# A change to a kernel

A Trainium2 kernel in raw Bass. Each change is traced through the code before it is run; then its result is given, and at the end why.

## The inputs

From the reference program:

~~~python
D_MODEL = 1024
BATCH = 1
SEQ = 2048
DEPTH = 1
D_MIX = D_MODEL
D_LRU = D_MIX // 2
D_HY = D_MIX - D_LRU
LRU_HEADS = 8
LRU_HEAD_DIM = D_LRU // LRU_HEADS
LRU_CONV = 4
LRU_C = 8.0
HY_ORDER = 2
HY_CONV = 3
HY_BANDS = 16
HY_EMB = 2 * HY_BANDS + 1
HY_FFN = 64
HY_FAST_DECAY_PCT = 0.3
HY_SLOW_DECAY_PCT = 1.5
HY_DECAY_TARGET = 1e-2
D_IN = 2 * D_LRU + (HY_ORDER + 1) * D_HY
N_GROUPS = 4
EXPERTS_PER_GROUP = 8
N_EXPERTS = N_GROUPS * EXPERTS_PER_GROUP
TOP_K = 2
D_EXPERT = D_MODEL // 2
MOE_BLOCK = 128
EPS = 1e-6
kernel_name = "hybrid_lru_hyena_hmoe_encoder"
~~~

The reference program's inputs, by name, type and shape:

~~~text
x: float32 [1, 2048, 1024]
norm_mix_g: float32 [1, 1024]
w_in: float32 [1, 1024, 2560]
lru_conv_w: float32 [1, 4, 512]
lru_conv_b: float32 [1, 512]
lru_wr_f: float32 [1, 8, 64, 64]
lru_br_f: float32 [1, 512]
lru_wi_f: float32 [1, 8, 64, 64]
lru_bi_f: float32 [1, 512]
lru_lambda_f: float32 [1, 512]
lru_wr_b: float32 [1, 8, 64, 64]
lru_br_b: float32 [1, 512]
lru_wi_b: float32 [1, 8, 64, 64]
lru_bi_b: float32 [1, 512]
lru_lambda_b: float32 [1, 512]
hy_conv_w: float32 [1, 3, 1536]
hy_conv_b: float32 [1, 1536]
hy_filt_w1: float32 [1, 33, 64]
hy_filt_b1: float32 [1, 64]
hy_filt_freq1: float32 [1, 64]
hy_filt_w2: float32 [1, 64, 64]
hy_filt_b2: float32 [1, 64]
hy_filt_freq2: float32 [1, 64]
hy_filt_w3: float32 [1, 64, 2048]
hy_skip: float32 [1, 2, 512]
grp_norm_lru_g: float32 [1, 512]
grp_norm_hy_g: float32 [1, 512]
w_out: float32 [1, 1024, 1024]
norm_ffn_g: float32 [1, 1024]
router_group_w: float32 [1, 1024, 4]
router_group_b: float32 [1, 4]
router_expert_w: float32 [1, 1024, 32]
router_expert_b: float32 [1, 32]
exp_w1: float32 [1, 32, 1024, 512]
exp_w3: float32 [1, 32, 1024, 512]
exp_w2: float32 [1, 32, 512, 1024]
norm_final_g: float32 [1024]
~~~

## The kernel

This version passes the check below. Parts that the changes do not touch are left out, as marked.

~~~python
import math
from contextlib import ExitStack
import numpy as np
import concourse.bass as bass
from concourse import mybir
from concourse.bass import ds
P = 128
SEQ, D = 2048, 1024
CH = 512
KC = D // P
CT = CH // P
NCHUNK = SEQ // 512
EPS = 1e-6
N = 2 * SEQ
R = 64
N1, N2 = P, N // P
HALF = N1 // 2
PAIRS = N2 // 2
NT = 16
N_GROUPS, PER_GROUP = 4, 8
N_EXP = N_GROUPS * PER_GROUP
D_EXP = 512
N_BLOCKS = SEQ * 2 // P + N_EXP
LEAD = 2
N_SLOTS = (LEAD + N_BLOCKS) * P
IDX_COLS = LEAD + N_BLOCKS + 2
F32, F16, I32 = mybir.dt.float32, mybir.dt.float16, mybir.dt.int32
# ... lines 28 to 31 left out
    def __init__(self, eng, sem, base=0):
        self.eng, self.sem, self.base, self.n = eng, sem, base, 0
# ... lines 34 to 37 left out
BASE = 16
# ... lines 39 to 55 left out
def in_place(nc, ctx, name, shape):
    offset = -(-nc.sbuf_base // 32) * 32
    low = ctx.enter_context(nc.sbuf_tensor(f"{name}_lo", shape, F32R))
    return low, nc.alloc_sbuf_tensor_at(f"{name}_raw", shape, F32, offset=offset)
def norm_and_filters(nc, dram, h_hi, h_lo, X, invn, ident, kst_out, marks):
    GROUPS = 4
# ... lines 62 to 65 left out
    with ExitStack() as ctx:
        sb = lambda name, shape, dt=F32: ctx.enter_context(nc.sbuf_tensor(name, shape, dt))
        sem = PhaseSemaphores(nc, ctx)
        feats_in, vec_in, w2_in, gain_in, ident_in, f_in = (sem(n, 0) for n in ("feats_in", "vec_in", "w2_in", "gain_in", "ident_in", "f_in"))
        x_in, dec_in = [sem(f"x_in{g}", 0) for g in range(GROUPS)], [sem(f"dec_in{s}", 0) for s in range(4)]
# ... lines 71 to 84 left out
        gain = sb("gain", [P, D])
# ... lines 86 to 97 left out
        pair = lambda name: ctx.enter_context(nc.psum_tensor(name, [P, 2, CH], F32))
        pk, pa = [pair("fk0"), pair("fk1")], [pair("fp0"), pair("fp1")]
        flat = [pk[n // 2][:, n % 2, :] for n in range(4)]
        junk = pa[1].rearrange("p a n -> p (a n)")
        per = NT // GROUPS
        FIRST = 6
        order = [*range(1, N2), 0]
# ... lines 105 to 157 left out
        def _(pe):
# ... lines 159 to 177 left out
            def generate(j):
                if j >= 2:
                    pe.wait_ge(k_ready, j - 1)
                for o in range(2):
                    for h in range(2):
                        rows, out = slice(R * h, R * h + R), slice(R * (h ^ o), R * (h ^ o) + R)
# ... lines 184 to 216 left out
        def _(act):
            for g in range(GROUPS):
                act.dma_start(X[:, g * per:(g + 1) * per, :], x_t[:, g * per:(g + 1) * per, :]).then_inc(x_in[g], 16)
            def square(first, last):
                for i in range(first, last):
                    if i % per == 0:
                        act.wait_ge(x_in[i // per], 16)
                    if i:
                        act.wait_ge(squares, i)
                    act.activation(junk, X[:, i, :], ACT.Square, accum_out=ssq[:, i:i + 1]).then_inc(squares, 1)
            def root(n):
# ... lines 228 to 330 left out
Q_CONV_W, Q_CONV_B, Q_BR, Q_BI, Q_LAM = 0, 4, (5, 7), (6, 8), (9, 10)
Q_HW, Q_HB, Q_GA, N_Q = 11, 20, 23, 25
Q_EXP = (25, 26)
def project_and_lru(nc, dram, h_hi, h_lo, invn, ident, ps, kst_out, marks):
    with ExitStack() as ctx:
        sb = lambda name, shape, dt=F32: ctx.enter_context(nc.sbuf_tensor(name, shape, dt))
        sem = PhaseSemaphores(nc, ctx)
# ... lines 338 to 341 left out
        exp_ready, tanh_ready, sqrt_ready, scanned, y_ready, y_out = (
# ... lines 343 to 358 left out
        I, Q = [spread_out.rearrange("p b l g n -> p (b l g n)"), hc[:, 1, :]], tst.rearrange("p t n -> p (t n)")
# ... lines 360 to 378 left out
        after = lambda f, n=3: 4 * f + n + 1
# ... lines 380 to 387 left out
        marks.update(weighed=weighed, xraw=xraw, WG=WG, fs=fs, mm_done=mm_done, evac=evac, tr_evac=tr_evac, xc_ready=xc_ready, sa_out=sa_out,
                     gates_done=after(gate_place[CT - 1] + 3), projected=after(place["g", CT - 1]),
                     last_chunk=lambda n: after(place["g", CT - 1], n))
        block = yield
        @block.sync
        def _(sp):
# ... lines 394 to 401 left out
            def store_y(c):
                sp.wait_ge(y_ready, c + 1)
                sp.dma_start(dram["YT"][:, :, c, :].rearrange("t p n -> p t n"), Q.rearrange("p (t n) -> p t n", n=P)).then_inc(y_out, 16)
            rows = [("lru_conv_w", Q_CONV_W), ("lru_conv_b", Q_CONV_B), ("lru_br_f", 5), ("lru_bi_f", 6),
# ... lines 406 to 449 left out
        def _(pe):
            def project(j):
                f, s = place[TILES[j]], j % 2
                pe.wait_ge(w_low, j + 1)
                for n in range(NCHUNK):
                    at_least(pe, evac, after(f - 1, n))
                    out = pj[n].rearrange("p (t q) -> p t q", q=P)
                    for k in range(KC):
                        cols = slice(k * P, k * P + P)
                        hi, lo = h_hi[:, 4 * n:4 * n + 4, cols], h_lo[:, 4 * n:4 * n + 4, cols]
# ... lines 460 to 475 left out
            def gate_quarters(c):
                pe.wait_ge(xc_ready, c + 1)
                pe.wait_ge(wg_in, 16 * 8 * (c + 1))
                for kind in range(2):
                    for n in range(NCHUNK):
# ... lines 481 to 483 left out
                        for d in range(2):
                            for h in range(2):
                                rows, out = halves[h], halves[h ^ d]
# ... lines 487 to 519 left out
        def _(act):
# ... lines 521 to 556 left out
            def decay(c, d):
# ... lines 558 to 567 left out
                act.activation(T[d], T[d], ACT.Tanh, scale=col_of(Q_LAM[d], c, d)).then_inc(tanh_ready, 1)
# ... lines 569 to 586 left out
            act.activation(sp8[:, 0, :], sp8[:, 0, :], ACT.Exp, scale=-1.0).then_inc(lam_exp, 1)
# ... lines 588 to 631 left out
        def _(dve):
            step = Steps(dve, steps)
            col = lambda q, c: PT[:, q, c:c + 1]
            def low(j):
                dve.wait_ge(w_high, j + 1)
                dve.tensor_tensor(w_lo[:, j % 2], raw_tile(j), w_hi[:, j % 2].bitcast(F32), ALU.subtract).then_inc(w_low, 1)
# ... lines 638 to 676 left out
            def gate_result(c):
                by_row = lambda a: a.rearrange("p (n q) -> p n q", n=HALF)
                for n in range(NCHUNK):
                    rows = slice(n * HALF // NCHUNK, (n + 1) * HALF // NCHUNK)
# ... lines 681 to 690 left out
            dve.memset(hraw[:, :, 1 + SEQ:], 0.0).then_inc(cleared, 1)
# ... lines 692 to 743 left out
def conv(nc, dram, h_at, ps, kst_out, marks):
    with ExitStack() as ctx:
        sb = lambda name, shape, dt=F32: ctx.enter_context(nc.sbuf_tensor(name, shape, dt))
        sem = PhaseSemaphores(nc, ctx)
# ... lines 748 to 756 left out
        next_phase = yield sem
        K = 1024
        at = lambda name, shape, offset, dt=F32: nc.alloc_sbuf_tensor_at(name, shape, dt, offset=offset)
# ... lines 760 to 858 left out
        def _(pe):
# ... lines 860 to 883 left out
            def inverse(n):
# ... lines 885 to 936 left out
        def _(act):
            def signal(n):
                for r in range(2):
# ... lines 940 to 942 left out
                    act.activation(zs[:, n % 2, r, :], pz[:, r, :], ACT.Copy).then_inc(zs_ready, 1)
            def result(n):
# ... lines 945 to 947 left out
                act.activation(qo[:, n % 2], pq[:, :, :], ACT.Copy).then_inc(q_evac, 1)
            def high(k):
                if k % 2 == 0:
                    act.wait_ge(wo_in[k // 2], 16)
                act.activation(w_hi[:, k, :], w_raw[:, k, :], ACT.Copy, scale=gAB[:, k // 4, k % 4:k % 4 + 1]).then_inc(w_high, 1)
# ... lines 953 to 962 left out
            for l in range(NT):
# ... lines 964 to 967 left out
                act.activation(spread_out[:, c % 3, l % 2 * 2, :], (pz, *pk)[l % 3][:, 0, :], ACT.Copy).then_inc(a_act, 1)
# ... lines 969 to 982 left out
        def _(dve):
# ... lines 984 to 1000 left out
            def low(k):
                dve.wait_ge(w_high, k + 1)
                dve.scalar_tensor_tensor(out=w_lo[:, k, :], in0=w_raw[:, k, :], scalar=gAB[:, k // 4, k % 4:k % 4 + 1], in1=w_hi[:, k, :].bitcast(F32),
                                         op0=ALU.mult, op1=ALU.subtract).then_inc(w_low, 1)
# ... lines 1005 to 1038 left out
    B, Inv = np.zeros((HALF, 2, N2, 2, N2)), np.zeros((HALF, 2, N2, 2, N2))
# ... lines 1040 to 1072 left out
def output_projection(nc, dram, ident, marks):
    NL = N_GROUPS + N_EXP
    with ExitStack() as ctx:
        sb = lambda name, shape, dt=F32: ctx.enter_context(nc.sbuf_tensor(name, shape, dt))
        sem = PhaseSemaphores(nc, ctx)
        stage_in, gate_in = [sem(f"stage5_in{s}", 0) for s in range(3)], [sem(f"gate5_in{s}", 0) for s in range(2)]
        y_in, x_in = [sem(f"y_in{s}", 0) for s in range(4)], [sem(f"x5_in{s}", 0) for s in range(2)]
# ... lines 1080 to 1089 left out
        LG, tables, next_phase = yield sem
# ... lines 1091 to 1093 left out
        X2 = sb("X2", [P, 4, D])
        rw, both = sb("rw", [P, KC, R]), sb("both", [P, NL])
        rb = sb("rb", [P, NL])
        gain = sb("gain_ffn", [P, D])
# ... lines 1098 to 1104 left out
        junk = sb("junk5", [P, D])
        st = sb("st5", [P, 2, 12])
        bank = lambda name: ctx.enter_context(nc.psum_tensor(name, [P, 512], F32))
# ... lines 1108 to 1115 left out
        def at_least(eng, s, count):
            if count > 0:
                eng.wait_ge(s, count)
        @block.sync
        def _(sp):
# ... lines 1121 to 1130 left out
            def load_x(t):
                at_least(sp, x2_ready, 2 * t - 2)
                for g in range(2):
                    sp.dma_start(xt[HALF * g:HALF * g + HALF, t % 2, :], x_t[t, g]).then_inc(x_in[t % 2], 16)
# ... lines 1135 to 1165 left out
            sp.wait_ge(table_in, 16 * len(tables))
        @block.gpsimd
        def _(pool):
            def order_quarters(t):
                pool.wait_ge(h_ready, t + 1)
                at_least(pool, h_out, 16 * t)
                pool.tensor_copy(h_quarters[:, :, :, :], h[:, t % 2, :].rearrange("p (q a k) -> p q k a", q=4, k=KC)).then_inc(quartered, 1)
# ... lines 1173 to 1185 left out
        def _(pe):
            def collect(t):
                pe.wait_ge(stage_in[t // 2 % 3], 16 * (t // 6) + 16)
                at_least(pe, zb_split, t)
                for g in range(2):
                    rows = slice(g * HALF, g * HALF + HALF)
# ... lines 1192 to 1212 left out
            def logits(n, tiles=slice(0, 2)):
# ... lines 1214 to 1217 left out
                for k in range(KC):
                    rows = slice(k % 2 * R, k % 2 * R + R)
# ... lines 1220 to 1266 left out
        def _(act):
            def first_half(t):
# ... lines 1269 to 1271 left out
                act.activation(sq[:, s, :], yt[:, t % 4, :], ACT.Square).then_inc(sq_ready, 1)
                at_least(act, projB, 2 * t - 2)
                act.activation(y_hi[:, s, 0, :], yt[:, t % 4, :], ACT.Copy).then_inc(ya_round, 1)
            def second_half(t):
# ... lines 1276 to 1280 left out
                act.activation(junk[:, 0:CH], z[:, s, :], ACT.Square, accum_out=st[:, s, 8:9]).then_inc(z_squared, 1)
                act.wait_ge(z_turned, t + 1)
                act.activation(y_hi[:, s, 1, :], pz[:, :], ACT.Copy).then_inc(zb_round, 1)
            def turned(t):
                for b in range(2):
                    act.wait_ge(tr, 2 * t + b + 1)
                    at_least(act, lg_mm, t // 2)
                    act.activation(hT[:, 4 * b:4 * b + 4, t % 2, :], by_k(pt[b]), ACT.Copy).then_inc(hT_ready, 1)
                act.wait_ge(quartered, t + 1)
                act.dma_start(dram["H2"][t * P:t * P + P, :], h_quarters.rearrange("p q k a -> p (q k a)")).then_inc(h_out, 16)
            def copy_logits(n):
                act.wait_ge(lg_mm, n + 1 + n // (NT // 2 - 1))
                at_least(act, folded, n)
                act.activation(lgS[:, :], lgT, ACT.Copy).then_inc(lg_copied, 1)
            first_half(0)
            second_half(0)
            for t in range(NT):
                s, q = t % 2, t % 4
                act.wait_ge(ms_inv, t + 1)
                act.activation(st[:, s, 4:6], st[:, s, 2:4], ACT.Sqrt).then_inc(rms_ready, 1)
# ... lines 1301 to 1308 left out
                act.dma_start(dram["X2"][t], X2[:, q, :]).then_inc(x2_out[q], 16)
                at_least(act, s2_ready, t)
                act.wait_ge(z_squared, min(t + 2, NT))
                act.activation(junk[:, :], X2[:, q, :], ACT.Square, accum_out=st[:, s, 9:10]).then_inc(s2_ready, 1)
                act.wait_ge(ms2_inv, t + 1)
                act.activation(st[:, s, 7:8], st[:, s, 6:7], ACT.Sqrt).then_inc(rs2, 1)
# ... lines 1315 to 1320 left out
        def _(dve):
            def add_bias(n):
                dve.wait_ge(folded, n + 1)
                dve.tensor_tensor(LG[:, 2 * n:2 * n + 2, :], pl, rb[:, :].unsqueeze(1).broadcast_to([P, 2, NL]), ALU.add).then_inc(lg_ready, 1)
# ... lines 1325 to 1331 left out
            def split_a(t):
# ... lines 1333 to 1335 left out
                dve.tensor_tensor(y_lo[:, s, 0, :], yt[:, t % 4, :], y_hi[:, s, 0, :].bitcast(F32), ALU.subtract).then_inc(ya_split, 1)
            def split_b(t):
                s = t % 2
                dve.wait_ge(zb_round, t + 1)
                dve.tensor_tensor(y_lo[:, s, 1, :], pz[:, :], y_hi[:, s, 1, :].bitcast(F32), ALU.subtract).then_inc(zb_split, 1)
# ... lines 1341 to 1343 left out
            for t in range(NT):
# ... lines 1345 to 1349 left out
                dve.tensor_scalar(st[:, s, 0:1], psq[:, 0:1], 1.0 / CH, EPS, ALU.mult, ALU.add).then_inc(ms, 1)
                dve.wait_ge(ms, t + 1)
                dve.reciprocal(st[:, s, 2:4], st[:, s, 0:2]).then_inc(ms_inv, 1)
# ... lines 1353 to 1355 left out
                dve.wait_ge(x_in[s], 32 * (t // 2) + 32)
# ... lines 1357 to 1377 left out
                dve.tensor_scalar(st[:, s, 10:11], st[:, s, 9:10], 1.0 / D, EPS, ALU.mult, ALU.add).then_inc(ms2, 1)
                dve.wait_ge(ms2, t + 1)
                dve.reciprocal(st[:, s, 6:7], st[:, s, 10:11]).then_inc(ms2_inv, 1)
# ... lines 1381 to 1385 left out
                dve.scalar_tensor_tensor(out=h[:, s, :], in0=X2[:, q, :], scalar=st[:, s, 7:8],
                                         in1=gain[:, :], op0=ALU.mult, op1=ALU.mult).then_inc(h_ready, 1)
            add_bias(NT // 2 - 1)
        yield
def route(nc, marks):
    NL = N_GROUPS + N_EXP
    FAR = 99.0
    with ExitStack() as ctx:
        sem = PhaseSemaphores(nc, ctx)
        steps, e_ready, exp_done, M_ready, counted = (sem(n) for n in ("r_steps", "e_ready", "exp_done", "M_ready", "counted"))
        place_ready, idx_mm, hit = sem("place_ready"), sem("idx_mm"), sem("hit")
        row_ready, col_ready, weight_mm = sem("row_ready"), sem("col_ready"), sem("weight_mm")
# ... lines 1398 to 1404 stand in the diff
            cursor[where] = offset + math.prod(shape[1:]) * (2 if dt == F16 else 4)
            return nc.alloc_sbuf_tensor_at(name, shape, dt, offset=offset)
        tri, ones, pos8, thr, tok, line, again, pad, quarter = (tables[n] for n in ("tri", "ones", "pos8", "thr", "tok", "line", "again", "pad", "quarter"))
        hit16, row16, col16 = (put("wy", n, [P, 2, NT, width], F16) for n, width in (("hit16", IDX_COLS), ("row16", P), ("col16", IDX_COLS)))
        row, col = put("wy", "row", [P, 2, NT, P], F32R), put("wy", "col", [P, 2, NT, 2, IDX_COLS], F32R)
        gates, g_hi, g_lo, slots = put("wy", "gates", [P, 2, NT]), put("wy", "g_hi", [P, 2, NT], F32R), put("wy", "g_lo", [P, 2, NT], F32R), put("wy", "slots", [P, 2, NT], I32)
        sb = lambda name, shape, dt=F32: put("xg", name, shape, dt)
        blank, token, pick = sb("blank", [P, IDX_COLS]), sb("token", [P, IDX_COLS], F16), sb("pick", [P, 4, 4, P // 4], F16)
        place_i, place = sb("place_i", [P, 2, 2, NT], I32), sb("place", [P, 2, 2, NT])
# ... lines 1414 to 1418 left out
        M = [sb(f"M{i}", [P, NT, N_GROUPS, PER_GROUP]) for i in range(2)]
        Ms, tri16, ones16 = sb("Ms", [P, N_EXP, NT], F16), sb("tri16", [P, P], F16), sb("ones16", [P, P], F16)
        base, total = sb("base", [P, N_EXP * NT]), sb("total", [P, N_EXP])
        over = sb("over", [P, N_EXP, NT - 1])
        nb, cum = sb("nb", [P, N_EXP]), sb("cum", [P, N_EXP])
# ... lines 1424 to 1429 stand in the diff
        block = yield
        @block.gpsimd
        def _(pool):
            by_quarter = ident[:, :].rearrange("p (j b) -> p j b", j=4)
            for q in range(4):
# ... lines 1435 to 1462 left out
        def _(act):
            act.activation(tri16[:, :], tri[:, :], ACT.Copy).then_inc(tables_ready, 1)
            act.activation(ones16[:, :], ones[:, :], ACT.Copy).then_inc(tables_ready, 1)
# ... lines 1466 to 1469 left out
            for c in range(2):
                act.wait_ge(hit, BASE + 2 * c + 2)
                act.activation(row[:, c, :, :], row16[:, c, :, :], ACT.Copy).then_inc(row_ready, 1)
        @block.vector
        def _(dve):
# ... lines 1475 to 1487 left out
            dve.tensor_tensor(e4[:, :, :], lg, over_last(m4[:, :], 4), ALU.subtract).then_inc(e_ready, 1)
# ... lines 1489 to 1493 left out
            dve.tensor_tensor(ex[:, :], m2[:, :], m1[:, :], ALU.subtract).then_inc(e_ready, 1)
# ... lines 1495 to 1529 left out
            for c in range(2):
                dve.tensor_tensor(hit16[:, c, :, :], across(line[:, 0:IDX_COLS], IDX_COLS), over_last(place[:, 0, c, :], IDX_COLS), ALU.is_equal).then_inc(hit, 1)
                dve.tensor_tensor(row16[:, c, :, :], across(line[:, :], P), over_last(place[:, 1, c, :], P), ALU.is_equal).then_inc(hit, 1)
                dve.wait_ge(hit, BASE + 2 * c + 2)
                dve.tensor_tensor(col16[:, c, :, :], hit16[:, c, :, :], over_last(tok[:, :], IDX_COLS), ALU.mult).then_inc(place_ready, 1)
            step(dve.tensor_copy(g_hi[:, :, :], gates[:, :, :]))
            step(dve.tensor_tensor(g_lo[:, :, :], gates[:, :, :], g_hi[:, :, :].bitcast(F32), ALU.subtract))
            def weigh(c, parts=(0, 1)):
                for part in parts:
                    g = (g_hi, g_lo)[part]
                    dve.tensor_tensor(col[:, c, :, part, :], hit16[:, c, :, :], over_last(g[:, c, :].bitcast(F32), IDX_COLS), ALU.mult).then_inc(col_ready, 1)
            weigh(0, (0,))
            dve.wait_ge(idx_mm, BASE + 1)
            dve.tensor_scalar(token[:, :], pr[:, 0:IDX_COLS], 1.0, 1.0, ALU.max, ALU.subtract).then_inc(token_ready, 1)
            step(dve.tensor_scalar(blank[:, :], pr[:, 0:IDX_COLS], 0.0, pad[:, 0:1], ALU.is_equal, ALU.mult))
            dve.scalar_tensor_tensor(out=spot[:, :], in0=pr[:, 0:IDX_COLS], scalar=-1.0, in1=blank[:, :], op0=ALU.add, op1=ALU.add).then_inc(idx_set, 1)
            dve.wait_ge(picked, BASE + 1)
# ... lines 1547 to 1552 stand in the diff
                dve.tensor_tensor(weight[:, :], weight[:, :], pw[:, IDX_COLS:2 * IDX_COLS], ALU.add).then_inc(weight_set, 1)
            marks["set_weight"] = set_weight
        yield
def experts(nc, dram, ident, marks):
    with ExitStack() as ctx:
        sb = lambda name, shape, dt=F32: ctx.enter_context(nc.sbuf_tensor(name, shape, dt))
        sem = PhaseSemaphores(nc, ctx)
        FT = D_EXP // P
        SLABS = KC + FT
# ... lines 1562 to 1576 stand in the diff
        marks["wh_at"] = -(-nc.sbuf_base // 32) * 32
        wh = [sb("wh_hi", [P, KC, D], F32R), sb("wh_lo", [P, KC, D], F32R)]
        marks["wy_at"] = nc.sbuf_base
# ... lines 1580 to 1591 stand in the diff
        py = [bank("pyy0"), bank("pyy1")]
        marks["banks"] = p1, p3, bank("pidx"), bank("pweights"), bank("pquarter")
        marks["ident"] = ident
        x_turned = xT.rearrange("p (j k b) -> p k j b", j=4, k=KC)
        by_part = lambda w, j: w[:, j:j + 2, :].rearrange("p t (c f) -> p c t f", c=2)
        by_j = lambda x: x.rearrange("p k (j b) -> p k j b", j=4)
        def per_block(eng, name, body, following=None, on=lambda e, r: None):
            B = eng.alloc_register(f"block_{name}")
            eng.reg_mov(B, 0)
            def blocks_of(e, r):
                n = eng.value_load(nblk[0:1, 0, ds(e, 1)], min_val=1, max_val=NT)
                with eng.Fori(0, n):
                    body(e, eng.snap(B))
                    on(e, r)
                    eng.reg_add(B, B, 1)
            with eng.Fori(0, N_EXP // 2 - (1 if following else 0)) as e2:
                for r in range(2):
                    blocks_of(e2 * 2 + r, r)
                    if following:
# ... lines 1611 to 1617 stand in the diff
            dve.memset(py[0][:, :], 0.0)
            dve.memset(py[1][:, :], 0.0).then_inc(y_done, 1)
        marks["clear_results"] = clear_results
        block = yield
        @block.sync
        def _(sp):
            with sp.Fori(0, N_EXP) as e:
                for pair in range(PAIRS):
                    if pair < D_PAIRS:
                        sp.wait_ge(lowered, BASE + (e - 1) * D_PAIRS + pair + 1)
                    else:
                        sp.wait_ge(lowered_last, BASE + e)
                    j = 2 * pair
                    if pair < H_PAIRS:
                        for c, name in enumerate(("exp_w1", "exp_w3")):
                            src = dram[name].rearrange("o e (p k) f -> p (o e) k f", p=P)[:, ds(e, 1), j:j + 2]
                            sp.dma_start(slabs[:, pair, c], src.rearrange("p a k f -> p (a k) f")).then_inc(raw_in[pair], 16)
                    else:
                        for k in (j - KC, j - KC + 1):
                            src = dram["exp_w2"].rearrange("o e (k p) f -> p (o e) k f", p=P)[:, ds(e, 1), k]
                            sp.dma_start(raw[:, KC + k, :], src.rearrange("p a f -> p (a f)")).then_inc(raw_in[pair], 16)
        @block.gpsimd
        def _(pool):
            def gather_first():
                for j in range(4):
                    pool.indirect_dma_start(out=xg[:, j, :], out_offset=None, in_=quarter_rows,
                                            in_offset=bass.IndirectOffsetOnAxis(ap=idx[:, j, LEAD:LEAD + 1], axis=0)).then_inc(xg_in, 16)
            def gather(B):
                pool.tensor_copy(cur[:, :], idx[:, :, ds(B + LEAD, 1)].rearrange("p j a -> p (j a)")).then_inc(idx_ready, 1)
                pool.wait_ge(idx_ready, BASE + B)
                pool.sem_inc(pool_passed, 1)
                for j in range(4):
                    pool.indirect_dma_start(out=xg[:, j, :], out_offset=None, in_=quarter_rows,
                                            in_offset=bass.IndirectOffsetOnAxis(ap=cur[:, j:j + 1], axis=0)).then_inc(xg_in, 16)
            def gather_after(B):
                pool.wait_ge(trx, BASE + B + 1)
                pool.wait_ge(xg_in, B * 64 + 64)
                gather(B + 1)
            def scatter(B):
                pool.wait_ge(y_evac, BASE + B + 1)
                pool.tensor_copy(cur_spot[:, :], spot[:, ds(B, 1)]).then_inc(spot_ready, 1)
                pool.wait_ge(spot_ready, BASE + B + 1)
                pool.sem_inc(pool_passed, 1)
# ... lines 1661 to 1666 stand in the diff
            def added(B):
# ... lines 1668 to 1673 stand in the diff
            gather_after(0)
            split_last(0, 0, 0)
            def body(e, B):
                scatter(B)
# ... lines 1678 to 1689 stand in the diff
            pe.reg_mov(e1, 0)
            pe.reg_mov(place1, 0)
            def products(acc, hi, lo, k, whi, wlo, n):
                for i, (x, w) in enumerate(((hi, whi), (hi, wlo), (lo, whi))):
                    mm = pe.matmul(acc[:, :], x[:, k, :], w, start=(k == 0 and i == 0), stop=(k == n - 1 and i == 2))
# ... lines 1695 to 1699 left out
            def y(B):
                e, place = pe.snap(e1), pe.snap(place1)
                pe.wait_ge(alo_ready, BASE + B + 1)
                pe.wait_ge(y_evac, BASE + B + 1)
                for k in range(FT):
                    if k == 0:
                        pe.wait_ge(lowered, BASE + e * D_PAIRS + D_PAIRS)
                    elif k == 2:
                        pe.wait_ge(lowered_last, BASE + e + 1)
# ... lines 1709 to 1714 left out
            def body(e, B):
                pe.wait_ge(a_ready, BASE + B + 1)
                for k in range(KC):
                    if k % 4 == 0:
                        pe.wait_ge(xlo_ready, BASE + B * 2 + k // 4 + 1)
                    if k % 2 == 0:
                        pe.wait_ge(lowered, BASE + e * D_PAIRS + k // 2 + 1)
                    for acc, cols in ((p1, slice(0, D_EXP)), (p3, slice(D_EXP, 2 * D_EXP))):
                        mm = products(acc, x_hi, x_lo, k, wh[0][:, k, cols], wh[1][:, k, cols], KC)
                    mm.then_inc(used, 1)
# ... lines 1725 to 1732 left out
        def _(act):
            def split_x(B):
                act.wait_ge(trx, BASE + B + 1)
                for h in range(2):
                    some = slice(4 * h, 4 * h + 4)
                    act.activation(by_j(x_hi[:, some, :]), x_turned[:, some], ACT.Copy).then_inc(xhi_ready, 1)
# ... lines 1739 to 1749 stand in the diff
                    j = 2 * pair
                    act.wait_ge(raw_in[pair], BASE + (e + 1) * 32)
                    if pair < H_PAIRS:
                        act.wait_ge(used, BASE + B * KC + j + 2 - KC)
                        act.activation(by_part(wh[0], j), slabs[:, pair], ACT.Copy).then_inc(rounded, 1)
                    else:
                        act.wait_ge(y_done, BASE + B + 1)
                        act.activation(wy[0][:, r * FT + j - KC:r * FT + j - KC + 2, :], raw[:, j:j + 2, :], ACT.Copy).then_inc(rounded, 1)
            split_w(0, 0, 0, range(H_PAIRS))
# ... lines 1759 to 1765 stand in the diff
            def body(e, B):
                split_a(B)
                store_y(B)
                act.wait_ge(used, BASE + B * KC + KC)
                act.wait_ge(a_ready, BASE + B + 1)
                act.activation(s1[:, :], p1[:, :], ACT.Silu).then_inc(s_ready, 1)
# ... lines 1772 to 1780 stand in the diff
                for h in range(2):
                    some = slice(4 * h, 4 * h + 4)
                    dve.wait_ge(xhi_ready, BASE + B * 2 + h + 1)
                    dve.tensor_tensor(by_j(x_lo[:, some, :]), x_turned[:, some], by_j(x_hi[:, some, :]).bitcast(F32), ALU.subtract).then_inc(xlo_ready, 1)
            def turn(B):
                dve.wait_ge(xg_in, B * 64 + 64)
                dve.wait_ge(xhi_ready, BASE + B * 2)
                dve.wait_ge(xlo_ready, BASE + B * 2)
                dve.transpose(xT[:, :], xg.rearrange("p j d -> p (j d)")).then_inc(trx, 1)
                dve.wait_ge(trx, BASE + B + 1)
            def split_a(B):
# ... lines 1792 to 1805 stand in the diff
            split_x(0)
            split_w(0, 0, 0, range(2, H_PAIRS))
            marks["set_weight"]()
            split_w(0, 0, 0, range(H_PAIRS, D_PAIRS))
            def body(e, B):
# ... lines 1811 to 1815 left out
                split_x(B + 1)
            split_a(per_block(dve, "dve", body, split_w))
        yield
def final_norm(nc, dram, marks):
    with ExitStack() as ctx:
# ... lines 1821 to 1836 stand in the diff
                    sp.dma_start(gain[:, :], dram["norm_final_g"].partition_broadcast(P)).then_inc(gain_in, 16)
            for t in range(NT):
                sp.wait_ge(o_ready, t + 1)
                for g in range(2):
                    sp.dma_start(out_t[t, g], x[HALF * g:HALF * g + HALF, t, :]).then_inc(o_out, 16)
            sp.wait_ge(o_out, 32 * NT)
# ... lines 1843 to 1858 stand in the diff
                dve.wait_ge(squared, t + 1)
                dve.tensor_scalar(st[:, t, 1:2], st[:, t, 0:1], 1.0 / D, EPS, ALU.mult, ALU.add).then_inc(mean, 1)
# ... lines 1861 to 1874 stand in the diff
    return dict(tri=np.triu(np.ones((P, P), np.float32), 1), ones=np.ones((P, P), np.float32),
                pos8=np.broadcast_to(np.arange(8, dtype=np.float32) - 99, (P, 8)).copy(),
                thr=np.broadcast_to(P * np.arange(1, NT, dtype=np.float32), (P, NT - 1)).copy(),
                tok=(tau[None] * P + p[:, None] + 1).astype(np.float32), pad=(SEQ + 1 + p[:, None]).astype(np.float32), quarter=(p[:, None] // 32).astype(np.float32), line=np.broadcast_to(np.arange(P, dtype=np.float32), (P, P)).copy(),
                again=np.broadcast_to(np.tile((tau > 0).astype(np.float32), N_EXP), (P, N_EXP * NT)).copy())
def build(nc, dram):
    for name, shape, dt in (("L", [2, P, NT, CH], F32), ("YT", [NT, P, CT, P], F32), ("KA", [2, P, N2, CH], F32), ("SA", [2, P, N2, CH], F32), ("SI", [2, P, N2, CH], F32),
                            ("H2", [SEQ, D], F32), ("X2", [NT + 1, P, D], F32)):
        dram[name] = nc.dram_tensor(f"scratch_{name}", shape, dt, kind="Internal").ap()
    with ExitStack() as ctx:
        sb = lambda stack, name, shape, dt=F32: stack.enter_context(nc.sbuf_tensor(name, shape, dt))
# ... lines 1886 to 1889 left out
        marks = {"pool_dma": [carried(n, 0) for n in ("pt_swapped", "xc_exchanged", "exchanged")]}
        with ExitStack() as phase:
# ... lines 1892 to 1903 left out
            filters.send((project_sem, convolve_sem))
# ... lines 1905 to 1911 left out
            convolve.send(output_sem)
            with nc.Block() as block:
                project.send(block)
                convolve.send(block)
            next(convolve, None)
            next(project, None)
        weight, spot = sb(ctx, "weight", [P, IDX_COLS]), sb(ctx, "spot", [P, IDX_COLS], I32)
        nblk = sb(ctx, "nblk", [P, 2, N_EXP], I32)
        xt_at = -(-nc.sbuf_base // 32) * 32
        LG = sb(ctx, "LG", [P, NT, N_GROUPS + N_EXP])
# ... lines 1922 to 1936 stand in the diff
            expert.send(block)
            final.send(block)
        for p in (final, expert, routing):
            next(p, None)
_INS = ["x", "norm_mix_g", "w_in", "lru_conv_w", "lru_conv_b", "lru_wr_f", "lru_br_f", "lru_wi_f", "lru_bi_f", "lru_lambda_f",
# ... lines 1942 to 1945 left out
def kernel(**inputs):
# ... lines 1947 to 1951 left out
    arrays, dram = {}, {}
    tables = {**transform_tables(), **routing_tables()}
# ... lines 1954 to 1956 left out
        dram[name] = nc.dram_tensor(f"in_{name}_dram", a.shape, _mybir.dt.from_np(a.dtype), kind="ExternalInput").ap()
# ... lines 1958 to 1961 left out
~~~

## The check

Each version is built for the chip and then run in the instruction-level simulator with its race detector on. The run must end, and the outputs must be finite and agree with the reference within bounds. A version can fail by a data race, a semaphore race, a deadlock, NaN or inf, wrong values, a read of memory that it has not written, or a refusal by the build. The simulator fills memory that was never written with NaN and refuses most reads of bytes that still belong to an earlier tile.

## Change 1, to the kernel above

~~~diff
--- before.py
+++ after.py
@@ -1398,7 +1398,7 @@
         idx_set, weight_set = sem("idx_set"), sem("weight_set")
         token_ready, picked, tables_ready, pick_ready = sem("token_ready"), sem("picked"), sem("tables_ready"), sem("pick_ready")
         marks.update(idx_set=idx_set, weight_mm=weight_mm, weight_set=weight_set)
-        LG, weight, idx, spot, nblk, tables = yield sem
+        LG, weight, idx, spot, nblk, tables, late_row, late_out = yield sem
         cursor = dict(wy=marks["wy_at"], xg=marks["xg_at"])
         def put(where, name, shape, dt=F32):
             offset = -(-cursor[where] // 32) * 32
@@ -1424,6 +1424,7 @@
         pos = sb("pos", [P, NT, N_EXP])
         sl = sb("sl", [P, 2, NT])
         ex, one1 = sb("ex", [P, NT]), sb("one1", [P, NT])
+        late_tile = put("wy", "late_tile", [P, IDX_COLS], I32)
         assert cursor["wy"] <= marks["wy_end"] and cursor["xg"] <= marks["xg_end"]
         pp, pt, pr, pw, pq = marks["banks"]
         ident = marks["ident"]
@@ -1547,6 +1548,11 @@
             dve.tensor_scalar(idx.rearrange("p j n -> p (j n)"), pq[:, 0:4 * IDX_COLS], quarter[:, 0:1], None, ALU.add).then_inc(idx_set, 1)
             weigh(0, (1,))
             weigh(1)
+            dve.wait_ge(idx_set, BASE + 2)
+            step(dve.tensor_scalar(late_row[:, :], spot[:, :], SEQ - 1, None, ALU.min))
+            step(dve.tensor_scalar(late_out[:, :], late_row[:, :], HALF - 1, 5, ALU.bitwise_and, ALU.logical_shift_left))
+            step(dve.tensor_scalar(late_tile[:, :], late_row[:, :], 6, None, ALU.arith_shift_right))
+            dve.tensor_tensor(late_out[:, :], late_out[:, :], late_tile[:, :], ALU.add).then_inc(weight_set, 1)
             def set_weight():
                 dve.wait_ge(weight_mm, BASE + 1)
                 step(dve.tensor_copy(weight[:, :], pw[:, 0:IDX_COLS]))
@@ -1562,15 +1568,17 @@
         PAIRS, H_PAIRS = SLABS // 2, KC // 2
         raw_in = [sem(f"raw_in{r}") for r in range(PAIRS)]
         pool_passed, act_passed = sem("pool_passed"), sem("act_passed")
-        xg_in, y_out, all_added = sem("xg_in", 0), sem("ye_out", 0), sem("all_added", 0)
-        marks["all_added"] = all_added
+        xg_in, y_out, mostly_added = sem("xg_in", 0), sem("ye_out", 0), sem("mostly_added", 0)
+        marks["mostly_added"] = mostly_added
         rounded, lowered, lowered_last, used = sem("w_rnd"), sem("w_low"), sem("w_low_last"), sem("w_used")
-        D_PAIRS = PAIRS - 1
+        D_PAIRS, LAST = PAIRS - 1, N_EXP - 1
         spot_ready, y_added = sem("spot_ready"), sem("y_added")
+        late_ready, late_in, late_stored = sem("late_ready"), [sem(f"late_in{i}", 0) for i in range(2)], sem("late_stored", 0)
+        marks["late_in"] = late_in
         idx_ready, trx, xhi_ready, xlo_ready = sem("idx_ready"), sem("trx"), sem("xhi_ready"), sem("xlo_ready")
         s_ready, a_ready, tra, ahi_ready, alo_ready, y_done, y_evac = (
             sem(n) for n in ("s_ready", "a_ready", "tra", "ahi_ready", "alo_ready", "y_done", "y_evac"))
-        nblk, idx, spot, weight, xT = yield sem
+        nblk, idx, spot, weight, xT, late_row, late_out = yield sem
         marks["raw_at"] = -(-nc.sbuf_base // 32) * 32
         raw = sb("w_raw", [P, SLABS, D])
         slabs = raw.rearrange("p s d -> p (s d)").rearrange("p (r c t f) -> p r c t f", c=2, t=2, f=D_EXP)
@@ -1580,12 +1588,14 @@
         wy = [sb("wy_hi", [P, 2 * FT, D], F32R), sb("wy_lo", [P, 2 * FT, D], F32R)]
         marks["wy_end"] = nc.sbuf_base
         cur, cur_spot = sb("curidx", [P, 4], I32), sb("curspot", [P, 1], I32)
+        cur_late = sb("curlate", [P, 2, 3], I32)
         marks["xg_at"] = nc.sbuf_base
         xg = sb("xg", [P, 4, D // 4])
+        x_hi_at = -(-nc.sbuf_base // 32) * 32
         x_hi, x_lo = sb("x_hi", [P, KC, P], F32R), sb("x_lo", [P, KC, P], F32R)
         s1, a = sb("s1", [P, D_EXP]), sb("a", [P, D_EXP])
         a_hi, a_lo = sb("a_hi", [P, FT, P], F32R), sb("a_lo", [P, FT, P], F32R)
-        yb = sb("yb", [P, D])
+        yb, yb_last = sb("yb", [P, D]), nc.alloc_sbuf_tensor_at("yb_last", [P, D], F32, offset=x_hi_at)
         marks["xg_end"] = nc.sbuf_base
         bank = lambda name: ctx.enter_context(nc.psum_tensor(name, [P, 512], F32))
         p1, p3, pta = bank("p1"), bank("p3"), bank("pta")
@@ -1611,7 +1621,7 @@
                         following(e2 * 2 + r + 1, eng.snap(B), 1 - r)
             if following:
                 blocks_of(N_EXP - 2, 0)
-                following(N_EXP - 1, eng.snap(B), 1)
+                following(LAST, eng.snap(B), 1)
                 blocks_of(N_EXP - 1, 1)
             return eng.snap(B)
         def clear_results(dve):
@@ -1661,6 +1671,8 @@
                 pool.indirect_dma_start(out=rows, out_offset=bass.IndirectOffsetOnAxis(ap=cur_spot[:, :], axis=0),
                                         in_=yb[:, :], in_offset=None, compute_op=ALU.add).then_inc(y_out, 16)
             def split_last(e, B, r):
+                if e is LAST:
+                    return
                 pool.wait_ge(rounded, BASE + e * PAIRS + PAIRS)
                 hi, lo = (v[:, r * FT + 2:r * FT + 4, :] for v in wy)
                 pool.tensor_tensor(lo, raw[:, SLABS - 2:SLABS, :], hi.bitcast(F32), ALU.subtract).then_inc(lowered_last, 1)
@@ -1668,6 +1680,7 @@
                 pool.wait_ge(y_out, B * 16 + 16)
                 pool.sem_inc(y_added, 1)
             rows = dram["X2"].rearrange("t p d -> (t p) d")
+            token_rows = dram["X2"][0:NT].rearrange("t p d -> (t p) d")
             quarter_rows = dram["H2"].rearrange("t (q d) -> (t q) d", q=4)
             pool.wait_ge(marks["idx_set"], BASE + 2)
             gather_first()
@@ -1678,12 +1691,33 @@
                 gather_after(B + 1)
                 added(B)
             B = per_block(pool, "pool", body, split_last)
-            for last in range(2):
-                scatter(B + last)
-                added(B + last)
-            pool.sem_inc(all_added, 1)
+            pool.wait_ge(used, BASE + B * KC)
+            pool.sem_inc(mostly_added, 1)
             pool.wait_ge(xg_in, B * 64 + 128)
             pool.sem_inc(pool_passed, 1)
+            pool.wait_ge(marks["weight_set"], BASE + 2)
+            for last in range(2):
+                for i, rows_of in enumerate((late_row, late_out, spot)):
+                    pool.tensor_copy(cur_late[:, last, i:i + 1], rows_of[:, ds(B + last, 1)]).then_inc(late_ready, 1)
+            for t in range(NT):
+                pool.wait_ge(marks["x_in"][t], 16)
+            pool.wait_ge(late_ready, BASE + 6)
+            for last, y in enumerate((yb, yb_last)):
+                pool.wait_ge(y_evac, BASE + B + last + 1)
+                pool.sem_inc(pool_passed, 1)
+                pool.indirect_dma_start(out=rows, out_offset=bass.IndirectOffsetOnAxis(ap=cur_late[:, last, 2:3], axis=0),
+                                        in_=y[:, :], in_offset=None, compute_op=ALU.add).then_inc(y_out, 16)
+                pool.wait_ge(y_out, B * 16 + 16 * last + 16)
+                pool.sem_inc(pool_passed, 1)
+            for last in range(2):
+                pool.indirect_dma_start(out=marks["x_late"][:, last, :], out_offset=None, in_=token_rows,
+                                        in_offset=bass.IndirectOffsetOnAxis(ap=cur_late[:, last, 0:1], axis=0)).then_inc(late_in[last], 16)
+            pool.wait_ge(marks["o_out"], 32 * NT)
+            for last in range(2):
+                pool.wait_ge(marks["late_normed"], last + 1)
+                pool.indirect_dma_start(out=dram["out"].rearrange("o t d -> (o t) d"), out_offset=bass.IndirectOffsetOnAxis(ap=cur_late[:, last, 1:2], axis=0),
+                                        in_=marks["x_late"][:, last, :], in_offset=None).then_inc(late_stored, 16)
+            pool.wait_ge(late_stored, 32)
         @block.tensor
         def _(pe):
             e1, place1 = pe.alloc_register("expert1"), pe.alloc_register("place1")
@@ -1739,11 +1773,14 @@
             def split_a(B):
                 act.wait_ge(tra, BASE + B + 1)
                 act.activation(a_hi[:, :, :], pta.rearrange("p (k n) -> p k n", k=FT), ACT.Copy).then_inc(ahi_ready, 1)
-            def store_y(B):
+            def store_y(B, out=yb):
                 act.wait_ge(y_done, BASE + B + 1)
-                act.wait_ge(y_added, BASE + B)
+                if out is yb:
+                    act.wait_ge(y_added, BASE + B)
+                else:
+                    act.wait_ge(xlo_ready, BASE + B * 2)
                 for c in range(2):
-                    copy = act.activation(yb[:, c * 512:(c + 1) * 512], py[c][:, :], ACT.Copy, scale=weight[:, ds(B, 1)])
+                    copy = act.activation(out[:, c * 512:(c + 1) * 512], py[c][:, :], ACT.Copy, scale=weight[:, ds(B, 1)])
                 copy.then_inc(y_evac, 1)
             def split_w(e, B, r, some=range(PAIRS)):
                 for pair in some:
@@ -1759,7 +1796,7 @@
             split_x(0)
             act.wait_ge(marks["weight_mm"], BASE + 1)
             split_w(0, 0, 0, range(H_PAIRS, PAIRS))
-            act.wait_ge(marks["weight_set"], BASE + 1)
+            act.wait_ge(marks["weight_set"], BASE + 2)
             act.wait_ge(a_ready, BASE + 1)
             act.activation(s1[:, 0:1], a[:, 0:1], ACT.Silu).then_inc(act_passed, 1)
             act.wait_ge(act_passed, BASE + 1)
@@ -1772,9 +1809,8 @@
                 split_x(B + 1)
             B = per_block(act, "act", body, split_w)
             split_a(B)
-            for last in range(2):
-                store_y(B + last)
-            act.sem_inc(act_passed, 1)
+            store_y(B)
+            marks["store_last"] = lambda: store_y(B + 1, yb_last)
         @block.vector
         def _(dve):
             def split_x(B):
@@ -1792,14 +1828,14 @@
                 dve.wait_ge(ahi_ready, BASE + B + 1)
                 dve.tensor_tensor(a_lo[:, :, :], pta.rearrange("p (k n) -> p k n", k=FT), a_hi[:, :, :].bitcast(F32), ALU.subtract).then_inc(alo_ready, 1)
             def split_w(e, B, r, some=range(D_PAIRS)):
-                for pair in some:
+                for pair in (range(PAIRS) if e is LAST else some):
                     j = 2 * pair
                     dve.wait_ge(rounded, BASE + e * PAIRS + pair + 1)
                     if pair < H_PAIRS:
                         dve.tensor_tensor(by_part(wh[1], j), slabs[:, pair], by_part(wh[0], j).bitcast(F32), ALU.subtract).then_inc(lowered, 1)
                     else:
                         hi, lo = (v[:, r * FT + j - KC:r * FT + j - KC + 2, :] for v in wy)
-                        dve.tensor_tensor(lo, raw[:, j:j + 2, :], hi.bitcast(F32), ALU.subtract).then_inc(lowered, 1)
+                        dve.tensor_tensor(lo, raw[:, j:j + 2, :], hi.bitcast(F32), ALU.subtract).then_inc(lowered if pair < D_PAIRS else lowered_last, 1)
             dve.memset(a[:, :], 0.0).then_inc(a_ready, 1)
             split_w(0, 0, 0, range(2))
             turn(0)
@@ -1821,16 +1857,20 @@
         sem = PhaseSemaphores(nc, ctx)
         gain_in, o_out = sem("gain8_in", 0), sem("o_out", 0)
         x_in = [sem(f"x8_in{t}", 0) for t in range(NT)]
-        squared, mean, inverse, root, o_ready = (sem(n, 0) for n in ("f_squared", "f_mean", "f_inverse", "f_root", "f_out"))
+        squared, mean, inverse, root, o_ready, late_normed = (sem(n, 0) for n in ("f_squared", "f_mean", "f_inverse", "f_root", "f_out", "late_normed"))
+        marks.update(x_in=x_in, o_out=o_out, late_normed=late_normed)
         yield sem
         at = lambda name, shape, offset: nc.alloc_sbuf_tensor_at(name, shape, F32, offset=offset)
         x, junk = at("xfin", [P, NT, D], marks["wh_at"]), at("junk8", [P, 2, D], marks["raw_at"])
-        gain, st = at("gain_fin", [P, D], marks["raw_at"] + 8 * D), at("st8", [P, NT, 4], marks["raw_at"] + 12 * D)
+        gain, st = at("gain_fin", [P, D], marks["raw_at"] + 8 * D), at("st8", [P, NT + 2, 4], marks["raw_at"] + 12 * D)
+        marks["x_late"] = x_late = at("x_late", [P, 2, D], marks["raw_at"] + 16 * D)
+        tile = lambda t: x[:, t, :] if t < NT else x_late[:, t - NT, :]
         out_t = dram["out"].rearrange("o (n l g) d -> l g n (o d)", g=2, l=NT)
+        STORE = 5
         block = yield
         @block.sync
         def _(sp):
-            sp.wait_ge(marks["all_added"], 1)
+            sp.wait_ge(marks["mostly_added"], 1)
             for t in range(NT):
                 sp.dma_start(x[:, t, :], dram["X2"][t]).then_inc(x_in[t], 16)
                 if t == 0:
@@ -1843,16 +1883,20 @@
         @block.scalar
         def _(act):
             def square(t):
-                act.wait_ge(x_in[t], 16)
+                act.wait_ge(x_in[t] if t < NT else marks["late_in"][t - NT], 16)
                 if t >= 2:
                     act.wait_ge(squared, t - 1)
-                act.activation(junk[:, t % 2, :], x[:, t, :], ACT.Square, accum_out=st[:, t, 0:1]).then_inc(squared, 1)
+                act.activation(junk[:, t % 2, :], tile(t), ACT.Square, accum_out=st[:, t, 0:1]).then_inc(squared, 1)
             square(0)
-            for t in range(NT):
-                if t + 1 < NT:
+            for t in range(NT + 2):
+                if t == STORE:
+                    marks["store_last"]()
+                if t + 1 < NT + 2 and t + 1 != NT:
                     square(t + 1)
                 act.wait_ge(inverse, t + 1)
                 act.activation(st[:, t, 3:4], st[:, t, 2:3], ACT.Sqrt).then_inc(root, 1)
+                if t + 1 == NT:
+                    square(NT)
         @block.vector
         def _(dve):
             def invert(t):
@@ -1861,14 +1905,16 @@
                 dve.wait_ge(mean, t + 1)
                 dve.reciprocal(st[:, t, 2:3], st[:, t, 1:2]).then_inc(inverse, 1)
             invert(0)
-            for t in range(NT):
-                if t + 1 < NT:
+            for t in range(NT + 2):
+                if t + 1 < NT + 2 and t + 1 != NT:
                     invert(t + 1)
                 dve.wait_ge(root, t + 1)
                 if t == 0:
                     dve.wait_ge(gain_in, 16)
-                dve.scalar_tensor_tensor(out=x[:, t, :], in0=x[:, t, :], scalar=st[:, t, 3:4], in1=gain[:, :],
-                                         op0=ALU.mult, op1=ALU.mult).then_inc(o_ready, 1)
+                dve.scalar_tensor_tensor(out=tile(t), in0=tile(t), scalar=st[:, t, 3:4], in1=gain[:, :],
+                                         op0=ALU.mult, op1=ALU.mult).then_inc(o_ready if t < NT else late_normed, 1)
+                if t + 1 == NT:
+                    invert(NT)
         yield
 def routing_tables():
     tau, p = np.arange(NT), np.arange(P)
@@ -1922,15 +1968,16 @@
         tables = {name: sb(ctx, f"{name}_table", list(dram[name].shape)) for name in ("tri", "ones", "pos8", "thr", "tok", "quarter", "line", "again", "pad")}
         xT = nc.alloc_sbuf_tensor_at("xT", [P, D], F32, offset=xt_at)
         idx = nc.alloc_sbuf_tensor_at("idx", [P, 4, IDX_COLS], I32, offset=xt_at + 4 * D)
-        assert xt_at + 4 * D + 16 * IDX_COLS <= nc.sbuf_base - 32
+        late_row, late_out = (nc.alloc_sbuf_tensor_at(n, [P, IDX_COLS], I32, offset=xt_at + 4 * D + -(-16 * IDX_COLS // 32) * 32 + i * -(-4 * IDX_COLS // 32) * 32) for i, n in enumerate(("late_row", "late_out")))
+        assert xt_at + 4 * D + 24 * IDX_COLS + 96 <= nc.sbuf_base
         routing, expert, final = route(nc, marks), experts(nc, dram, ident, marks), final_norm(nc, dram, marks)
         last_sems = [next(p) for p in (routing, expert, final)]
         output.send((LG, tables, last_sems))
         with nc.Block() as block:
             output.send(block)
         next(output, None)
-        expert.send((nblk, idx, spot, weight, xT))
-        routing.send((LG, weight, idx, spot, nblk, tables))
+        expert.send((nblk, idx, spot, weight, xT, late_row, late_out))
+        routing.send((LG, weight, idx, spot, nblk, tables, late_row, late_out))
         next(final)
         with nc.Block() as block:
             routing.send(block)
~~~

### Trace

1. The diff, in order.
- `route`: receives `late_row`, `late_out`; puts `late_tile` at the end of "wy"; four new vector instructions; `weight_set` now rises twice.
- `experts` setup: `all_added` becomes `mostly_added`; `LAST=31`; new `late_ready`, `late_in`, `late_stored`, `cur_late`; `yb_last` laid over `x_hi`.
- Pool: `split_last` skips expert 31. The tail copies the indices, scatters the last two columns after the `x_in` waits, gathers `x_late`, and stores into `out`.
- Scalar: `store_y(B+1, yb_last)` moves into the final phase at `STORE = 5`; the `weight_set` wait becomes `BASE + 2`.
- Vector: `split_w` for expert 31 also lowers pair 5.
- `final_norm`: 18 tiles, with `x_late` at `raw_at + 16*D`.
- `build`: the two index buffers lie behind `idx`.

2. Index space. N_BLOCKS = 32+32 = 64, IDX_COLS = 68. From `xt_at`: xT is 0..4096, idx 4096..5184, late_row 5184..5456, late_out 5472..5744. The region was LG (2304), tri 512, ones 512, pos8 32, thr 64, tok 64, quarter 32, line 512, which puts `again` at about 4032..6080 and `pad` after it. Both new buffers fall inside `again`. Is `again` still read? `idx` already overwrites part of the same table, and its write comes earlier on the vector queue than `late_row`. The new assert needs 5824 against about 6112. Neither new buffer overlaps anything still read.

3. `late_tile`. Printed "wy" puts: 4352+8192+4352+16384+17408+512 = 51200 bytes; plus 272 is below 65536 (further puts in left-out lines would hit the assert). The weight_mm wait lets scalar write `wy[0]` slots 0..3, bytes 0..16383 only. `late_tile` is at or beyond 51200, in `wy_lo` slot 4 or later, first rewritten for expert 1. No clash.

4. Index arithmetic. X2 row = 128t + 64g + n. `out_t` with `(n l g)` gives token 32n + 2t + g. `(row & 63) << 5` is 32n and `row >> 6` is 2t+g: correct. Row 2047 maps to 63*32+31 = 2047. Padding spots SEQ+p are clamped to 2047, a real row. Both bit operations of one instruction are bitwise on int32, legal on the vector engine; the sum is below 2^24. Each of the first three goes through `step`, so the add that depends on them follows them, and `spot` is covered by `idx_set, BASE + 2`.

5. `weight_set`. `late_out` raises it to BASE+1, `set_weight` to BASE+2, both on the vector queue. Scalar and pool wait for BASE+2, so neither takes the first increment for the second. The index buffers are complete then too.

6. Shared `lowered_last`. Pool gives 31 increments (experts 0..30), vector one (31). Could vector's stand in for pool's at the tensor engine's wait for expert 30, BASE+31? Expert 31 pair 5 is loaded only after `sp.wait_ge(lowered_last, BASE + e)` = BASE+31, then rounded, then lowered by vector. All pool increments come first. `e is LAST` sees the Python int 31 only in the unrolled call; inside the Fori it is an expression. Vector waits `rounded` at BASE+31*6+6, which scalar reaches before blocks of expert 31. No cycle.

7. Counts after the loop, B blocks. The cleared bank gives y_done BASE+1; y(B), holding block B-1, gives BASE+B+2. store_y(B) raises y_evac to BASE+B+1, which y(B) needs; it stays before the final phase. store_y(B+1) waits for BASE+B+2. For B = 32 these are BASE+34, BASE+33 and BASE+34.

8. `yb_last` over `x_hi`. The last body runs `split_x(B + 1)`, a dummy for block B, on scalar and vector. Its vector reads raise xlo_ready to BASE+2B+2, but `store_y` waits only BASE+2B. Does scalar overwrite `x_hi` under vector's read? At t=5 scalar has passed `act.wait_ge(inverse, 5)`. Vector raises `inverse` after its split_x and split_a in its own queue. VectorE's queue is strict FIFO, and the chain continues through `mean` waits; the last dummy read precedes several completed vector instructions. Tensor reads of `x_hi` precede y(B), covered by y_done. The suspicion closes through `inverse`, not through the printed xlo wait.

9. Early start of the final phase. `pool.wait_ge(used, BASE + B * KC)` covers every read of `wh`, and these waited for lowered pairs 0..3, so raw slabs 0..7 are free. `x` uses 64 KiB = wh; junk, gain, st (288 bytes) and x_late use raw slabs 0..5. y(B) still reads `wy`, untouched. `added(B-1)` has completed all earlier scatters before `mostly_added`.

10. X2 accesses. Pool waits for all 16 `x_in[t]` before a late scatter, so loads cannot meet accumulates. The scatters are separated: waits at 16B+16 and 16B+32. The gather follows both, so each late row is final. cur_late is read after `late_ready, BASE + 6`. Column B+1 is at most 65, inside 68.

11. Final loops. t=0: square(1), root 1. t=5: store_last, square(6). t=15: square(16) is deferred until after root 16, on `late_in[0]`; vector likewise defers invert(16). t=16: square(17), invert(17). t=17: nothing beyond. late_normed reaches 1 and 2. Pool gets its last `y_evac` at t=5, and scalar waits on `late_in` only from t=15, so scalar is not waiting on pool's late gathers when it owes the store.

12. Stores into `out`. `o_out, 32 * NT` orders the 32 direct stores before both late stores. Between the two late stores there is only `late_normed, last + 1`; the first DMA may be in flight when the second is issued. Do they overlap? Row 2047 from padding, and tokens routed to both blocks, can appear in both. The Trainium skill's page on DMA says that two DMAs through one engine are not ordered. The bytes are identical though: both gathers read final X2 and take the same arithmetic path. Values cannot go wrong, whichever lands; duplicates within one DMA are likewise equal. What remains is an unordered write pair that a detector could report; whether it resolves indirect rows is not decided by the printed lines. The final wait for 32 covers both.

13. Weighing. Slots, counts, index mapping and aliasing close. The riskiest new alias is `yb_last`, closed by `act.wait_ge(inverse, t + 1)` before t=5. The remaining exposure is the pair of late stores to `out`, harmless in value, possible as a reported data race. No certain failure was found, so a pass is forecast, with the race as the main alternative.

Verdict before the run: it passes the check (chance of passing: 69 in 100).

### Result

The version failed with a data race.

~~~text
RaceCondition: Single-core race (core 0)
WRITE(out_0_dram) without proper synchronization with prior op WRITE(out_0_dram) that updates late_stored to 16, but this WRITE only waited on late_stored >= 0 since its last clear or decrement (64 increments before that are not counted). Both are SDMA packets (numbered per (queue, engine) ring, over the whole run, in the order their producers registered them): prior is packet #266 on SWDGE queue 0 (qPoolDynamic) engine 0; current is packet #267 on SWDGE queue 0 (qPoolDynamic) engine 8: different SDMA engines of one queue, and nothing but a waited semaphore orders packets across engines. Remed [cut]
Prior Instruction I-10514 :  PL DMACopy out=[dt.float32@out_0_dram_set:[[1024, 2048], [1, 1024]]] in=[dt.float32@x_late_9694_set:[[2048, 128], [1, 1024]], dt.int32@curlate_set+1:[[6, 128], [1, 1]], R[Pool_last_index_10512]] queue=qPoolDynamic mode=Copy oob_is_err=True cce_op=AluOpType.bypass single_packet=False ant_dge_precooked=False  update:S[late_stored]+=16
Current Instruction I-10518 :  PL DMACopy out=[dt.float32@out_0_dram_set:[[1024, 2048], [1, 1024]]] in=[dt.float32@x_late_9694_set+1024:[[2048, 128], [1, 1024]], dt.int32@curlate_set+4:[[6, 128], [1, 1]], R[Pool_last_index_10516]] queue=qPoolDynamic mode=Copy oob_is_err=True cce_op=AluOpType.bypass single_packet=False ant_dge_precooked=False  update:S[late_stored]+=16
~~~

## Trying a fix

Step 12 found this pair: I-10514, on engine 0, and I-10518, on engine 8, both write `out_0_dram`, with `late_stored >= 0` as the only wait. The second store needs the first one's full 16; a wait inside the store loop supplies it.

~~~diff
--- before.py
+++ after.py
@@ -1718,5 +1718,5 @@
                 pool.indirect_dma_start(out=dram["out"].rearrange("o t d -> (o t) d"), out_offset=bass.IndirectOffsetOnAxis(ap=cur_late[:, last, 1:2], axis=0),
                                         in_=marks["x_late"][:, last, :], in_offset=None).then_inc(late_stored, 16)
-            pool.wait_ge(late_stored, 32)
+                pool.wait_ge(late_stored, 16 * last + 16)
         @block.tensor
         def _(pe):
~~~

The wait for 16 completes the first store before the second is issued, and the wait for 32 still ends the queue. `late_normed` does not depend on `late_stored`, so no cycle arises, and no space changes. The late scatters already have such waits, and the late gathers fill separate halves of `x_late`. What remains is a wrong value or an end-of-run fault that the stop at I-10518 hid; that risk is small. Chance of passing: 90 in 100.

The patched version passed the check.

The run confirms that a wait on `late_stored` between the two stores closes the race. The patch cures the ordering and gives up the overlap of those stores. The patched version was not run on a chip. The text of the try calls `late_stored >= 0` "the only wait"; it is the only one on `late_stored`, for I-10518 also follows `pool.wait_ge(marks["late_normed"], last + 1)`.

## Why change 1 failed

Sharing a queue does not order packets on different DMA engines; a waited semaphore does, as the message itself says. A later store that may write the same rows must therefore be ordered behind the earlier one, for instance by a wait for its full increment. `late_normed` orders only the normalisation before the store that reads it.

Before the change, `out` was written by the 32 direct stores alone. Their rows are disjoint, so they needed no order among themselves.

On a chip, harm is unlikely (not run): both gathers follow both accumulates, so a row present in both tiles, such as clamped row 2047, goes through the same operations to the same bytes. The order of two equal writes does not matter, so the objection is the checker's.

The trace in hindsight. Step 12 found the exact pair, and that the first DMA may be in flight. It then let "The bytes are identical though" weigh against a failure. Equal bytes answer the chip question, not the check, which fails on two accesses that nothing orders.

The step also left open whether the detector resolves indirect rows. Even resolved rows gave little comfort, since `spot` clamped by `SEQ - 1` sends any padding to row 2047, and one token may lie in both columns. The same hunk showed the contrast: the two accumulates are separated by `pool.wait_ge(y_out, B * 16 + 16 * last + 16)`, while the stores had no such line until the patched version.

Step 13 therefore ranked the only open unordered pair below a pass. Step 8 reaches a true conclusion about the `yb_last` alias but misreads its guard. `store_last` calls `store_y(B + 1, yb_last)`, so inside it `xlo_ready, BASE + B * 2` means BASE+2B+2 in the outer B, not BASE+2B. The printed wait therefore covers the last dummy `split_x` reads of `x_hi` by itself, and step 8 is wrong that the closure does not come through it.

To carry over. When several DMA stores into one DRAM tensor may name the same rows, as indirect ones can, look for a wait for the previous store's full completion increment before the next issue. Equal bytes make the overlap harmless in value but do not order the writes for the race check.
